# A change to a kernel

A Trainium2 kernel in raw Bass for eight cores. Each change is traced through the code before it is run; then its result is given, and at the end why.

## The inputs

From the reference program:

~~~python
D_MODEL = 1024
BATCH = 16
SEQ = 256
DEPTH = 2
DEC_BATCH = 4
DEC_SEQ = 1024
PAST_LEN = 512
GRID_W = 64
HEAD_DIM = 64
N_Q_HEADS = D_MODEL // 128
N_KV_HEADS = 2
GROUP = N_Q_HEADS // N_KV_HEADS
WINDOW = 128
ATTN_BLOCK = 128
ROPE_THETA = 10000.0
ROPE_AXIS_DIM = HEAD_DIM // 2
LRU_WIDTH = D_MODEL // 2
LRU_BLOCKS = 8
LRU_BLOCK_DIM = LRU_WIDTH // LRU_BLOCKS
LRU_CONV = 4
LRU_C = 8.0
CONF_WIDTH = D_MODEL // 2
CONF_CONV = 31
N_BRANCH = 3
BRANCH_WIDTH = D_MODEL // 2
Q_WIDTH = N_Q_HEADS * HEAD_DIM
KV_WIDTH = N_KV_HEADS * HEAD_DIM
IN_WIDTH = Q_WIDTH + 2 * KV_WIDTH + LRU_WIDTH + 2 * CONF_WIDTH
IN_SPLITS = (Q_WIDTH, Q_WIDTH + KV_WIDTH, Q_WIDTH + 2 * KV_WIDTH, Q_WIDTH + 2 * KV_WIDTH + LRU_WIDTH)
D_FF = 2816
FFN_CONV = 3
N_MOD = 6
ALPHA = (2 * DEPTH) ** 0.25
BETA = (8 * DEPTH) ** -0.25
LN_EPS = 1e-5
NEG_INF = -1e30
def setup_inputs(seed: int = 0) -> dict:
    key = jax.random.key(seed)
    ks = iter(jax.random.split(key, 48))
    f32 = jnp.float32
    def nrm(shape, scale):
        return jax.random.normal(next(ks), shape, f32) * scale
    u = jax.random.uniform(next(ks), (DEPTH, 2, LRU_WIDTH), f32, 0.9, 0.999)
    a_base = u ** (1.0 / LRU_C)
    lru_lambda = jnp.log(a_base) - jnp.log1p(-a_base)
    D = D_MODEL
    return {
        'x_prompt': nrm((BATCH, SEQ, D), 1.0),
        'x_sample': nrm((DEC_BATCH, DEC_SEQ, D), 1.0),
        'cache_k': nrm((DEC_BATCH, DEPTH, PAST_LEN, N_KV_HEADS, HEAD_DIM), 1.0),
        'cache_v': nrm((DEC_BATCH, DEPTH, PAST_LEN, N_KV_HEADS, HEAD_DIM), 1.0),
        'state_lru': nrm((DEC_BATCH, DEPTH, 2, LRU_WIDTH), 0.5),
        'c': nrm((DEC_BATCH, D), 1.0),
        'c_ctx': nrm((D,), 1.0),
        'w_mod': nrm((DEPTH, D, N_MOD * D), 0.5 * D ** -0.5),
        'b_mod': nrm((DEPTH, N_MOD * D), 0.01),
        'w_in': nrm((DEPTH, D, IN_WIDTH), D ** -0.5),
        'attn_sink': nrm((DEPTH, N_Q_HEADS), 1.0),
        'lru_conv_w': nrm((DEPTH, LRU_CONV, LRU_WIDTH), LRU_CONV ** -0.5),
        'lru_conv_b': nrm((DEPTH, LRU_WIDTH), 0.02),
        'lru_wa': nrm((DEPTH, 2, LRU_BLOCKS, LRU_BLOCK_DIM, LRU_BLOCK_DIM), LRU_BLOCK_DIM ** -0.5),
        'lru_ba': nrm((DEPTH, 2, LRU_WIDTH), 0.02),
        'lru_wx': nrm((DEPTH, 2, LRU_BLOCKS, LRU_BLOCK_DIM, LRU_BLOCK_DIM), LRU_BLOCK_DIM ** -0.5),
        'lru_bx': nrm((DEPTH, 2, LRU_WIDTH), 0.02),
        'lru_lambda': lru_lambda,
        'conf_dw_w': nrm((DEPTH, CONF_CONV, CONF_WIDTH), CONF_CONV ** -0.5),
        'conf_dw_b': nrm((DEPTH, CONF_WIDTH), 0.02),
        'conf_ln_g': 1.0 + nrm((DEPTH, CONF_WIDTH), 0.02),
        'conf_ln_b': nrm((DEPTH, CONF_WIDTH), 0.02),
        'w_branch': nrm((DEPTH, N_BRANCH, BRANCH_WIDTH, D), BRANCH_WIDTH ** -0.5),
        'w_merge': nrm((DEPTH, D, N_BRANCH * D), D ** -0.5),
        'b_merge': nrm((DEPTH, N_BRANCH * D), 0.02),
        'w_out': nrm((DEPTH, D, D), BETA * D ** -0.5),
        'ln1_g': 1.0 + nrm((DEPTH, D), 0.02),
        'ln1_b': nrm((DEPTH, D), 0.02),
        'ffn_w_up': nrm((DEPTH, D, 2 * D_FF), D ** -0.5),
        'ffn_conv_w': nrm((DEPTH, FFN_CONV, 2 * D_FF), FFN_CONV ** -0.5),
        'ffn_conv_b': nrm((DEPTH, 2 * D_FF), 0.02),
        'ffn_w_down': nrm((DEPTH, D_FF, D), BETA * D_FF ** -0.5),
        'ln2_g': 1.0 + nrm((DEPTH, D), 0.02),
        'ln2_b': nrm((DEPTH, D), 0.02),
    }
~~~

## The kernel

This version passes the check below. Parts that the changes do not touch are left out, as marked.

~~~python
from contextlib import ExitStack
import itertools
import numpy as np
import concourse.bass as bass
import concourse.mybir as mybir
from concourse.bass_utils import run_bass_kernel_spmd
F32 = mybir.dt.float32
BF16 = mybir.dt.bfloat16
AF = mybir.ActivationFunctionType
ALU = mybir.AluOpType
D = 1024
T = 1024
DEPTH = 2
# ... lines 14 to 21 left out
NSLOT = 4
# ... lines 23 to 34 left out
WIN_CHUNKS = ["kA", "v", "q0", "q1", "q2", "q3", "xb0", "xb1", "xb2", "xb3",
# ... lines 36 to 53 left out
def weight_tiles():
    names = []
    for l in range(DEPTH):
        if l == 0:
            names += [(("mod", 0, j), 8, 512) for j in range(4)]
        names += [(("win", l, j), 8, WIN_TILES[j][1]) for j in range(3)]
        names += [(("mod", l, j), 8, 512) for j in range(4, 12)]
        names += [(("win", l, 3), 8, 512), (("win", l, 4), 8, 512)]
        for n in range(8):
            names += [(("mg", l, n), 24, 128), (("br", l, n), 12, 128)]
            if l + 1 < DEPTH and 2 <= n < 6:
                names += [(("mod", l + 1, n - 2), 8, 512)]
# ... lines 66 to 69 left out
    for name, kc, ncols in names:
        own = name[0] != "mod" and name[:2] != ("win", 0)
# ... lines 72 to 91 left out
        self.ins = ins
    def then_inc(self, sig, event):
        sig.mark(event)
        if self.ins is not None:
            self.ins.then_inc(sig.sem, sig.step)
# ... lines 97 to 100 left out
    def wait_ge(self, sig, event):
        if self.e is None:
            return
        v = sig.value[event]
        if self.seen.get(sig, 0) < v:
            self.e.wait_ge(sig.sem, v)
            self.seen[sig] = v
    def matmul(self, out, lhsT, rhs, start, stop):
        return Ins(self.e and self.e.matmul(out, lhsT, rhs, start=start, stop=stop))
    def transpose(self, out, in_, identity):
        return Ins(self.e and self.e.transpose(out=out, in_=in_, identity=identity))
    def activation(self, out, in_, func, **kw):
        return Ins(self.e and self.e.activation(out=out, in_=in_, func=func, **kw))
# ... lines 114 to 121 left out
    def tensor_copy(self, out, in_):
        return Ins(self.e and self.e.tensor_copy(out=out, in_=in_))
# ... lines 124 to 131 left out
class Banks:
    def __init__(self):
        self.of = {}
# ... lines 135 to 138 left out
    def turn(self):
        b = self.i % 7
        self.i += 1
        return b
# ... lines 143 to 146 left out
    def turn8(self):
        b = self.i % 8
        self.i += 1
        return b
    def take(self, group, b):
        before = self.held.get(b)
        self.held[b] = group
        self.of[group] = b
        return before
def build_program():
# ... lines 157 to 173 left out
    ident_d = din("ident", [128, 128])
# ... lines 175 to 184 left out
    xT = sb("xT", [128, 8, T], F32)
    hT = sb("hT", [128, 8, T], BF16)
    wsl = sb("wsl", [128, NSLOT, SLOT_ELEMS], BF16)
    ident = sb("ident", [128, 128], F32)
# ... lines 189 to 196 left out
    modT = sb("modT", [128, DEPTH, 48], F32)
    der = sb("der", [128, 32], F32)
# ... lines 199 to 211 left out
    attnT = sb("attnT", [128, 4, T], BF16)
    lruT = sb("lruT", [128, 4, T], BF16)
# ... lines 214 to 225 left out
    psum = es.enter_context(nc.psum_tensor("ps", [128, 8, 512], F32))
# ... lines 227 to 234 left out
    def af32(off, shape):
        n = int(np.prod(shape[1:]))
        return shaped(arena[0:shape[0], off // 4:off // 4 + n], shape[1:])
    def abf(off, shape):
        n = int(np.prod(shape[1:]))
        return shaped(arena_b[0:shape[0], off // 2:off // 2 + n], shape[1:])
    def halves(ap):
        return ap.rearrange("p (s t) -> p s t", s=2)
    def by_flag(ap):
        return bass.broadcast_tensor_aps(ap, flag[:, 0:1].rearrange("p (a b) -> p a b", a=1))
    def segs(ap):
        return ap.rearrange("p (s t) -> p s t", s=NSEG)
    def tsl(th):
        return slice(th * 512, (th + 1) * 512)
# ... lines 249 to 255 stand in the diff
    NPT = 6
    pt = [abf(16384 + i * 2048, [128, 2, 512]) for i in range(NPT)]
    kraw = af32(16384, [128, T])
    vraw = af32(20480, [128, T])
    vaug = abf(28672, [128, 4, 8, 128])
    cvaug = abf(36864, [128, 4, 4, 128])
    ktok = af32(40960, [128, 8, 128])
    vtok = af32(45056, [128, 8, 128])
    ckf = af32(49152, [128, 4, 128])
    cksf = af32(51200, [128, 4, 128])
    rsh = (af32(14336, [128, 512]), af32(55296, [128, 512]))
    rt1 = (af32(53248, [128, 512]), af32(57344, [128, 512]))
    rd = af32(57344, [128, 512])
    ob = af32(59392, [128, 512])
    xl = [af32(i * 4096, [128, T]) for i in range(2)]
    xlb = abf(8192, [128, T])
    w4 = [abf(10240, [128, 32, 32]), confT2[:, 2 * NSEG * UPP:2 * NSEG * UPP + 1024].rearrange("p (a b) -> p a b", a=32)]
    Ib = [[af32(12288 + (2 * i + d) * 4096, [128, T]) for d in range(2)] for i in range(2)]
    Ab = [af32(28672 + d * 4096, [128, T]) for d in range(2)]
    Sb = [af32(36864 + d * 4096, [128, T]) for d in range(2)]
    cvo = af32(45056, [128, 4, T])
    mergeT = abf(0, [128, 8, T])
    s01 = af32(16384, [128, 2, 2, 512])
    s2 = af32(24576, [128, 4, 512])
    m01 = af32(32768, [128, 4, 512])
    mtmp = af32(40960, [128, 2, 512])
    gtail = abf(0, [128, 2, T])
    gl = abf(4096, [128, 2, T])
    gt_ = af32(8192, [128, 2, T])
    dnw = abf(16384, [128, 4, NFF, 128])
    vt = af32(53248, [128, 2, T])
    taps = (gt_, vt)
    cmean, crstd, csq, ccv = af32(4096, [128, T]), af32(8192, [128, T]), abf(0, [128, 2, T]), abf(12288, [128, 2, T])
    mean2 = af32(38912, [128, 2, 512])
    rstd2 = af32(43008, [128, 2, 512])
    sq2 = abf(47104, [128, 3, 512])
    cv2 = abf(50176, [128, 3, 512])
    YT = [af32(o, [128, 1024]) for o in (4096, 8192, 12288, 53248, 57344, 16384, 20480, 24576)]
    def gTc(c):
        if c < 4:
            return lruT[:, c, :]
        if c < 8:
            return confT[:, c - 4, :]
        if c < 12:
            return attnT[:, c - 8, :]
# ... lines 301 to 306 left out
    wpos = {tile[0]: i for i, tile in enumerate(wtiles)}
    def slot_view(s, kc, ncols):
        return wsl[:, s, 0:kc * ncols].rearrange("p (k n) -> p k n", k=kc)
    def weight_source(kind, l, j, kc, ncols, off):
        if kind == "mod":
# ... lines 312 to 317 left out
    def wview(name):
        i = wpos[name]
        return slot_view(i % NSLOT, *wtiles[i][1:3])
# ... lines 321 to 324 left out
    ld = {n: sig("ld_" + n, 16) for n in ("ident", "vecs", "cond", "flag", "h0", "ropec", "ropes", "mask", "lruw", "stk")}
    xin_in = [sig("xin%d" % i, 16) for i in range(8)]
    w_in = [sig("w_in%d" % i, 16) for i in range(NSLOT)]
# ... lines 328 to 334 left out
    grp = sig("grp")
    pv_done = sig("pv_done")
    ln_sum = sig("ln_sum")
    by_act = sig("by_act")
    by_dve = sig("by_dve")
# ... lines 340 to 343 left out
    h_ok = sig("h_ok")
# ... lines 345 to 382 left out
    banks = Banks()
# ... lines 384 to 386 left out
    def PG(group):
        return psum[:, banks.of[group], :]
    def PG2(group):
        b = banks.of[group]
# ... lines 391 to 396 left out
    for c in range(4):
        for th in range(2):
            tl = [("ctx", kc, 0, 0) for kc in range(4)] + [("band",) + bt for bt in band_tiles(th)]
            for ti, t_ in enumerate(tl):
                att_tiles.append((c, th, ti, len(tl), t_))
# ... lines 402 to 407 left out
    def pe_bank(pe, group, b):
        before = banks.take(group, b)
        if before in by_act.value:
            pe.wait_ge(by_act, before)
        if before in by_dve.value:
            pe.wait_ge(by_dve, before)
        return PB(b)
    def pe_pair_at(pe, group, b0):
        for b in (b0, b0 + 1):
            before = banks.held.get(b)
            if before in by_act.value:
                pe.wait_ge(by_act, before)
            if before in by_dve.value:
                pe.wait_ge(by_dve, before)
            banks.held[b] = group
        banks.of[group] = b0
        return psum[:, b0:b0 + 2, :]
    def pe_weights(pe, name):
        i = wpos[name]
        pe.wait_ge(w_in[i % NSLOT], i)
        return wview(name)
    def pe_mod(pe, l, j, n4s=range(4)):
        wv = pe_weights(pe, ("mod", l, j))
        pe.wait_ge(scond_ok, 0)
        if n4s[0] == 0 and j == 0:
            pe_bank(pe, ("mod", l, "A"), MODB)
        elif n4s[0] == 0 and j == 4:
            pe_bank(pe, ("mod", l, "B"), MODB)
        ps = PB(MODB)
# ... lines 437 to 441 left out
        if n4s[-1] == 3:
            ins.then_inc(grp, ("mod", l, j))
            w_end[wpos[("mod", l, j)]] = ("mod", l, j)
    def pe_win(pe, l, cname, ths=(0, 1), turn=banks.turn):
        col = WIN_CHUNKS.index(cname) * 128
        j = [i for i, (c0, n_) in enumerate(WIN_TILES) if c0 <= col < c0 + n_][0]
        off = col - WIN_TILES[j][0]
        wv = pe_weights(pe, ("win", l, j))
        for th in ths:
            ps = pe_bank(pe, ("win", l, cname, th), turn())
            for kc in range(8):
                pe.wait_ge(h_ok, (l, 0, kc, th))
# ... lines 454 to 462 stand in the diff
                pe.wait_ge(by_act, ("win", l, "kA" if name == "k" else "v", th))
                ps = pe_bank(pe, ("tok", l, name, th), banks.turn8())
                for q in range(4):
                    blk = th * 4 + q
                    ins = pe.transpose(ps[:, q * 128:(q + 1) * 128], raw[:, blk * 128:(blk + 1) * 128], ident[:])
                ins.then_inc(grp, ("tok", l, name, th))
        for vi, (sig_, src) in enumerate(((ck_in, ckf), (cks_in, cksf))):
            pe.wait_ge(sig_, l)
            ps = pe_bank(pe, ("ck", l, vi), banks.turn8())
            for kc in range(4):
                ins = pe.transpose(ps[:, kc * 128:(kc + 1) * 128], src[:, kc, :], ident[:])
            ins.then_inc(grp, ("ck", l, vi))
    def pe_scores(pe, l, gi):
        c, th, ti, ntl, (kind, kb, jl, jh) = att_tiles[gi]
        g = c // 2
        pe.wait_ge(rot_ok, (l, "q%d" % c, th))
        ps = pe_pair_at(pe, ("S", l, gi), 2 * (gi % 2))
        ver = [0 if e_ == g else 1 for e_ in range(2)]
        own = [slice(64 * e_, 64 * e_ + 64) for e_ in range(2)]
        if kind == "ctx":
            pe.wait_ge(by_act, ("ck", l, 1))
            for e_ in range(2):
                ins = pe.matmul(ps[:, e_, :], ckT[own[e_], ver[e_], kb * 128:(kb + 1) * 128], qT[own[e_], c, tsl(th)],
                                start=True, stop=True)
        else:
            pe.wait_ge(rot_ok, (l, "kA", 1))
            pe.wait_ge(ld["mask"], 0)
# ... lines 490 to 497 left out
    def pe_values(pe, l, gi):
        c, th, ti, ntl, (kind, kb, jl, jh) = att_tiles[gi]
# ... lines 500 to 508 left out
        for e_ in range(2):
            group = ("O", l, c, th, e_)
            if ti == 0:
                pe_bank(pe, group, 4 + (2 * (c * 2 + th) + e_) % 3)
            vv = cvaug[:, g * 2 + e_, kb, :] if kind == "ctx" else vaug[:, g * 2 + e_, kb, :]
            ins = pe.matmul(PG(group)[:, q0:q1], vv, pt[gi % NPT][:, e_, 0:q1 - q0], start=(ti == 0), stop=(ti == ntl - 1))
            ins.then_inc(pv_done, (l, gi, e_))
    def pe_attn(pe, l):
        for gi in range(NT + LAG):
# ... lines 518 to 522 left out
            if gi == NT:
                banks.i = 0
# ... lines 525 to 527 left out
    def pe_pair(pe, group):
        return pe_pair_at(pe, group, 2 * banks.turn4())
    def pe_local_conv(pe, l, c):
        ps = pe_pair(pe, ("lc", l, c))
# ... lines 532 to 534 left out
        for th in range(2):
# ... lines 536 to 539 left out
    def pe_gates(pe, l, c):
        pe.wait_ge(ld["lruw"], l)
        pe.wait_ge(xlb_ok if c else xl_ok, (l, c))
        for d, gt in GATES:
            ps = pe_pair(pe, ("gt", l, c, d, gt))
            for th in range(2):
                ins = pe.matmul(ps[:, th, :], lruw[:, (d * 2 + gt) * 4 + c, :], xlb[:, tsl(th)], start=True, stop=True)
            ins.then_inc(grp, ("gt", l, c, d, gt))
    def pe_glu_in(pe, l, c):
        j = 3 + c // 2
        wv = pe_weights(pe, ("win", l, j))
        for i, name in enumerate(("a", "g")):
            off = (c % 2) * 256 + i * 128
            ps = pe_pair(pe, (name, l, c))
            for th in range(2):
                for kc in range(8):
                    ins = pe.matmul(ps[:, th, :], wv[:, kc, off:off + 128], hT[:, kc, tsl(th)], start=(kc == 0), stop=(kc == 7))
            ins.then_inc(grp, (name, l, c))
        w_end[wpos[("win", l, j)]] = ("g", l, c)
# ... lines 559 to 566 left out
        for th in range(2):
# ... lines 568 to 580 left out
    def pe_conf_sums(pe, l, c):
        if c == 0:
            for q in range(4):
                pe_bank(pe, ("cln", l, q), q)
# ... lines 585 to 587 left out
        for th in range(2):
            pe.matmul(PG(("cln", l, th)), onesb[:, :], ccv[:, c % 2, tsl(th)], start=(c == 0), stop=(c == 3))
            ins = pe.matmul(PG(("cln", l, 2 + th)), onesb[:, :], csq[:, c % 2, tsl(th)], start=(c == 0), stop=(c == 3))
        ins.then_inc(ln_sum, (l, "c", c))
    def pe_gate_in(pe, l, it, bank):
        n, th = it // 2, it % 2
        wg = pe_weights(pe, ("mg", l, n))
        for b in range(3):
            ps = pe_bank(pe, ("G", l, it, b), bank())
            for kc in range(8):
                ins = pe.matmul(ps, wg[:, b * 8 + kc, :], hT[:, kc, tsl(th)], start=(kc == 0), stop=(kc == 7))
            ins.then_inc(grp, ("G", l, it, b))
        w_end[wpos[("mg", l, n)]] = ("G", l, n * 2 + 1, 2)
    def pe_branch(pe, l, it, b, bank):
        n, th = it // 2, it % 2
# ... lines 603 to 609 left out
        src = (attnT, lruT, confT)[b]
        ps = pe_bank(pe, ("P", l, it, b), bank())
        for kc in range(4):
            ins = pe.matmul(ps, wb[:, 4 * b + kc, :], src[:, kc, tsl(th)], start=(kc == 0), stop=(kc == 3))
        ins.then_inc(grp, ("P", l, it, b))
        w_end[wpos[("br", l, n)]] = ("P", l, n * 2 + 1, 2)
    def pe_merge(pe, l):
# ... lines 617 to 633 left out
        pe_bank(pe, ("fin", l), 4)
        pe.transpose(PB(4)[0:32, 0:128], fin[:, :], ident[:]).then_inc(grp, ("fin", l))
        banks.i = 0
        for it in range(4):
            pe_branch(pe, l, it, 2, banks.turn)
        for it in range(4, 16):
            pe_gate_in(pe, l, it, banks.turn)
            for b in range(3):
                pe_branch(pe, l, it, b, banks.turn)
            if l + 1 < DEPTH and it % 2 == 1 and it < 12:
                pe_mod(pe, l + 1, (it - 5) // 2)
    def pe_sums(pe, l, tag, th, n):
        idx = th * 8 + n
        if n == 0:
            for q in range(2):
                pe_bank(pe, ("ln", l, tag, th, q), 4 + 2 * th + q)
        pe.wait_ge(consts, "ones")
        pe.wait_ge(ln_act, (l, tag, "copy", idx))
        pe.matmul(PG(("ln", l, tag, th, 0)), onesb[:, :], cv2[:, idx % 3, :], start=(n == 0), stop=(n == 7))
        pe.matmul(PG(("ln", l, tag, th, 1)), onesb[:, :], sq2[:, idx % 3, :], start=(n == 0),
                  stop=(n == 7)).then_inc(ln_sum, (l, tag, idx))
    def pe_out(pe, l):
        for idx in range(16 + LN_LAG):
            if idx < 16:
                th, n = idx // 8, idx % 8
                wv = pe_weights(pe, ("out", l, n // 4))
                pe.wait_ge(by_dve, ("P", l, 14 + th, 2))
                ps = pe_bank(pe, ("out", l, n, th), idx % 4)
                for kc in range(8):
                    ins = pe.matmul(ps, wv[:, kc, (n % 4) * 128:(n % 4 + 1) * 128], mergeT[:, kc, tsl(th)],
                                    start=(kc == 0), stop=(kc == 7))
                ins.then_inc(grp, ("out", l, n, th))
                w_end[wpos[("out", l, n // 4)]] = ("out", l, n, 1)
            if idx >= LN_LAG:
                pe_sums(pe, l, "1", (idx - LN_LAG) // 8, (idx - LN_LAG) % 8)
    def pe_up(pe, l, i, hv, th):
# ... lines 670 to 673 left out
        ps = PG2(group)
        co = hv * 256 + (i % 2) * 128
        for kc in range(8):
            pe.wait_ge(h_ok, (l, 1, kc, th))
            ins = pe.matmul(ps[:, th, :], wv[:, kc, co:co + 128], hT[:, kc, tsl(th)], start=(kc == 0), stop=(kc == 7))
        if th == 1:
            ins.then_inc(grp, group)
            w_end[wpos[("up", l, i // 2)]] = group
    def pe_ffn(pe, l):
        for th in range(2):
# ... lines 684 to 690 left out
        banks.i = 0
    def pe_dn_part(pe, l, th, n, k0, k1):
# ... lines 693 to 698 left out
        if k0 == 0:
            pe_bank(pe, group, (th * 8 + n) % 4)
        for kc in range(k0, k1):
            pe.wait_ge(gate_ok, (l, kc))
            ins = pe.matmul(PG(group), wv[:, kc, :], gTc(kc)[:, tsl(th)], start=(kc == 0), stop=(kc == NFF - 1))
        if k1 == NFF:
            ins.then_inc(grp, group)
            if n >= 4:
                w_end[wpos[("dn", l, n)]] = group
    def pe_yt(pe, tb, b0):
        for half in range(2):
            pe.wait_ge(xn_ok, (DEPTH - 1, "2", 7, tb // 4))
            ps = pe_bank(pe, ("yt", tb, half), b0 + half)
            for q in range(4):
                ins = pe.transpose(ps[:, q * 128:(q + 1) * 128], xT[:, half * 4 + q, tb * 128:(tb + 1) * 128], ident[:])
            ins.then_inc(grp, ("yt", tb, half))
    def pe_dn(pe, l):
        for n in range(3):
            pe_dn_part(pe, l, 0, n, 0, NFF - 2)
        for idx in range(16 + LN_LAG):
            if idx < 3:
                pe_dn_part(pe, l, 0, idx, NFF - 2, NFF)
            elif idx < 16:
                pe_dn_part(pe, l, idx // 8, idx % 8, 0, NFF)
            if idx >= LN_LAG:
                pe_sums(pe, l, "2", (idx - LN_LAG) // 8, (idx - LN_LAG) % 8)
            if l == DEPTH - 1 and idx in YT_AT:
                for tb in YT_AT[idx]:
# ... lines 727 to 741 stand in the diff
                    pe_mod(pe, 0, j)
            pe_attn_in(pe, l)
            pe_attn(pe, l)
            pe_lru(pe, l)
            pe_merge(pe, l)
            pe_out(pe, l)
            pe_ffn(pe, l)
            pe_dn(pe, l)
        for tb in range(4, 8):
            pe_yt(pe, tb, 2 * (tb % 2))
    def act_squares(act, l, tag, kind, th, n):
        idx = th * 8 + n
        act.wait_ge(by_dve, (kind, l, n, th))
        if idx >= 3:
            act.wait_ge(ln_sum, (l, tag, idx - 3))
        act.activation(sq2[:, idx % 3, :], xT[:, n, tsl(th)], AF.Square).then_inc(ln_act, (l, tag, "sq", idx))
        act.activation(cv2[:, idx % 3, :], xT[:, n, tsl(th)], AF.Copy).then_inc(ln_act, (l, tag, "copy", idx))
    def act_mean(act, l, tag, th):
        ps = PG(("ln", l, tag, th, 0))
        act.wait_ge(ln_sum, (l, tag, th * 8 + 7))
        act.activation(rstd2[:, th, :], ps, AF.Square, scale=1.0 / D).then_inc(ln_act, (l, tag, "msq", th))
        act.activation(mean2[:, th, :], ps, AF.Copy, scale=1.0 / D).then_inc(by_act, ("ln", l, tag, th, 0))
    def act_rstd(act, l, tag, th):
# ... lines 765 to 767 left out
        act.activation(rstd2[:, th, :], rstd2[:, th, :], AF.Exp, scale=-0.5).then_inc(ln_act, (l, tag, "rstd", th))
    def act_h(act, l, tag, th, c):
        act.wait_ge(ln_dve, (l, tag, "z", th, c))
        z = xT[:, c, tsl(th)]
        if tag == "2" and l + 1 == DEPTH:
            act.activation(z, z, AF.Identity, bias=V(l, "l2b", c, 1), scale=V(l, "l2g", c, 1)).then_inc(xn_ok, (l, tag, c, th))
# ... lines 774 to 776 left out
        act.activation(hT[:, c, tsl(th)], z, AF.Identity, bias=gb[:, part, 1, c:c + 1],
                       scale=gb[:, part, 0, c:c + 1]).then_inc(h_ok, (l if part else l + 1, part, c, th))
    def act_x(act, l, tag, c):
        act.wait_ge(h_ok, (l, 1, c, 1) if tag == "1" else (l + 1, 0, c, 1))
        g, b_ = ("l1g", "l1b") if tag == "1" else ("l2g", "l2b")
        act.activation(xT[:, c, :], xT[:, c, :], AF.Identity, bias=V(l, b_, c, 1), scale=V(l, g, c, 1)).then_inc(xn_ok, (l, tag, c))
    def act_yt(act, tb):
        act.wait_ge(grp, ("yt", tb, 0))
        act.activation(YT[tb][:, 0:512], PG(("yt", tb, 0)), AF.Copy).then_inc(by_act, ("yt", tb, 0))
# ... lines 786 to 799 left out
                for tb in YT_AT.get(n + 8, ()):
                    act_yt(act, tb)
        act_mean(act, l, tag, 1)
        act_rstd(act, l, tag, 1)
        for c in range(8):
            act_h(act, l, tag, 1, c)
    def act_prepare(act):
        for l in range(DEPTH):
            act.activation(derl[:, l, 8:16], V(l, "llam", 0, 8), AF.Exp, scale=-1.0).then_inc(pre_act, (l, "exp"))
            act.activation(esink[:, l, :], V(l, "sink", 0, 8), AF.Exp).then_inc(pre_act, (l, "sink"))
# ... lines 810 to 823 stand in the diff
        act.wait_ge(grp, ("win", l, "v", th))
# ... lines 825 to 830 stand in the diff
        for th in range(2):
            act_attn_in(act, l, th)
        for name, tok in (("k", ktok), ("v", vtok)):
            for th in range(2):
                group = ("tok", l, name, th)
                act.wait_ge(grp, group)
                act.activation(tok[:, th * 4:(th + 1) * 4, :], PG(group).rearrange("p (q t) -> p q t", q=4),
                               AF.Copy).then_inc(by_act, group)
        for vi in range(2):
            act.wait_ge(grp, ("ck", l, vi))
            act.activation(ckT[:, vi, :], PG(("ck", l, vi)), AF.Copy).then_inc(by_act, ("ck", l, vi))
        for gi in range(NT):
# ... lines 843 to 847 left out
            if kind == "ctx":
                act.wait_ge(consts, "ctxb")
                act.activation(pt[gi % NPT], ps, AF.Exp, scale=0.125, bias=ctxb[:, 0:1]).then_inc(by_act, ("S", l, gi))
            else:
                n = (jh - jl + 1) * 128
                act.activation(pt[gi % NPT][:, :, 0:n], ps[:, :, 0:n], AF.Exp, scale=0.125).then_inc(by_act, ("S", l, gi))
    def act_xl(act, l, c):
# ... lines 855 to 857 left out
        act.activation(two(xl[c % 2]), PG2(("lc", l, c)), AF.Identity, bias=V(l, "lcb", c, 1)).then_inc(by_act, ("lc", l, c))
    def act_lru_gates(act, l, c):
        act.wait_ge(pre_dve, "half")
        for d, gt in GATES:
# ... lines 862 to 871 left out
            act.activation(two(dst), PG2(group), AF.Tanh, bias=derl[:, l, o:o + 1], scale=0.5).then_inc(by_act, group)
    def act_decay(act, l, c):
        act.wait_ge(pre_dve, "lam")
        for d in range(2):
# ... lines 876 to 879 left out
            act.activation(Ab[d], Sb[d], AF.Exp, bias=clh, scale=clh).then_inc(exp_ok, (l, c, d))
            act.wait_ge(exp_ok, (l, c, d))
            act.activation(Sb[d], Ab[d], AF.Square).then_inc(sqr_ok, (l, c, d))
    def act_glu_gate(act, l, c):
        act.wait_ge(grp, ("g", l, c))
        act.activation(two(cvo[:, c, :]), PG2(("g", l, c)), AF.Tanh, scale=0.5).then_inc(by_act, ("g", l, c))
    def act_root(act, l, c):
        for d in range(2):
            act.wait_ge(sqr_ok, (l, c, d))
            act.activation(Sb[d], Sb[d], AF.Sqrt, bias=0.25, scale=-0.25).then_inc(root_ok, (l, c, d))
    def act_conv_out(act, l, c):
        act.wait_ge(grp, ("cc", l, c))
        act.activation(two(cvo[:, c, :]), PG2(("cc", l, c)), AF.Identity, bias=V(l, "cb", c, 1)).then_inc(by_act, ("cc", l, c))
    def act_lru(act, l):
# ... lines 894 to 897 left out
        act.activation(xlb, xl[0], AF.Copy).then_inc(xl_ok, (l, 0))
# ... lines 899 to 905 left out
    def act_conf_square(act, l, c):
        act.wait_ge(by_dve if c < 3 else by_act, ("cc", l, c))
# ... lines 908 to 911 left out
    def act_gate(act, l, it):
        n = it // 2
        for b in range(3):
            act.wait_ge(grp, ("G", l, it, b))
            if b < 2:
                if it >= 2:
                    act.wait_ge(by_dve, ("P", l, it - 2, b))
                dst = s01[:, it % 2, b, :]
            else:
                if it >= 4:
                    act.wait_ge(by_dve, ("P", l, it - 4, 2))
                dst = s2[:, it % 4, :]
            act.activation(dst, PG(("G", l, it, b)), AF.Tanh, bias=hbm[:, l, b * 8 + n:b * 8 + n + 1],
                           scale=0.5).then_inc(by_act, ("G", l, it, b))
    def act_merge(act, l):
# ... lines 927 to 935 left out
        for th in range(2):
            ps = PG(("cln", l, th))
            act.wait_ge(ln_sum, (l, "c", 3))
            act.activation(crstd[:, tsl(th)], ps, AF.Square, scale=inv).then_inc(ln_act, (l, "c", "msq", th))
            act.activation(cmean[:, tsl(th)], ps, AF.Copy, scale=inv).then_inc(by_act, ("cln", l, th))
# ... lines 941 to 944 left out
        act.activation(crstd, crstd, AF.Exp, scale=-0.5).then_inc(ln_act, (l, "c", "rstd"))
        act_gate(act, l, 3)
        for c in range(4):
            act.wait_ge(ln_dve, (l, "c", "norm", c))
            act.activation(confT[:, c, :], cvo[:, c, :], AF.Silu, bias=V(l, "clb", c, 1),
                           scale=V(l, "clg", c, 1)).then_inc(conf_ok, (l, c))
# ... lines 951 to 953 left out
        act.activation(fint[:, :], PG(("fin", l))[0:32, 0:128], AF.Copy).then_inc(by_act, ("fin", l))
# ... lines 955 to 958 left out
    def act_ffn(act, l):
        for i in range(NFF + 1):
            if i < NFF:
                if i >= 2:
                    act.wait_ge(gate_ok, (l, i - 2))
                for hv in range(2):
                    act.wait_ge(grp, ("up", l, i, hv))
                    act.activation(two(taps[hv][:, i % 2, :]), PG2(("up", l, i, hv)), AF.Identity, bias=V(l, "fcb", hv * 22 + i, 1),
                                   scale=V(l, "fcw", 44 + hv * 22 + i, 1)).then_inc(centre, (l, i, hv))
            if i >= 1:
                c = i - 1
                act.wait_ge(by_dve, ("up", l, c, 0))
                if c >= 2:
                    act.wait_ge(gate_ok, (l, c - 2))
                act.activation(gl[:, c % 2, :], gt_[:, c % 2, :], AF.Gelu_apprx_tanh).then_inc(gelu_ok, (l, c))
                if 1 <= c <= 8:
                    act_x(act, l, "1", c - 1)
    def act_program(act):
        act.wait_ge(ld["ident"], 0)
        act.activation(identb[:], ident[:], AF.Copy).then_inc(identb_ok, 0)
        act.wait_ge(ld["cond"], 0)
# ... lines 980 to 990 stand in the diff
            act_merge(act, l)
            act_proj_ln(act, l, "1", "out")
            act_ffn(act, l)
            act_proj_ln(act, l, "2", "dn")
        for tb in range(4, 8):
            act_yt(act, tb)
    def dve_mod_a(dve, l):
        dve.wait_ge(grp, ("mod", l, 3))
        dve.tensor_tensor(modT[:, l, 0:16], PB(MODB)[:, 0:16], V(l, "bmod", 0, 16), ALU.add).then_inc(by_dve, ("mod", l, "A"))
        dve.wait_ge(by_dve, ("mod", l, "A"))
        dve.tensor_scalar(der[:, 0:8], modT[:, l, 8:16], 1.0, ALU.add).then_inc(mod_ok, (l, "A"))
        if l > 0:
            dve.wait_ge(mod_ok, (l, "A"))
            dve.tensor_tensor(gb[:, 0, 0, :], der[:, 0:8], V(l - 1, "l2g", 0, 8), ALU.mult)
            dve.tensor_tensor(gb[:, 0, 1, :], der[:, 0:8], V(l - 1, "l2b", 0, 8), ALU.mult).then_inc(mod_ok, (l, "bs"))
            dve.wait_ge(mod_ok, (l, "bs"))
            dve.tensor_tensor(gb[:, 0, 1, :], gb[:, 0, 1, :], modT[:, l, 0:8], ALU.add).then_inc(mod_ok, (l, "gb"))
    def dve_mod_b(dve, l):
        dve.wait_ge(grp, ("mod", l, 11))
        dve.tensor_tensor(modT[:, l, 16:48], PB(MODB)[:, 16:48], V(l, "bmod", 16, 32), ALU.add).then_inc(by_dve, ("mod", l, "B"))
        dve.wait_ge(by_dve, ("mod", l, "B"))
        dve.tensor_scalar(der[:, 8:16], modT[:, l, 16:24], 0.5 / ALPHA, ALU.mult)
        dve.tensor_scalar(der[:, 24:32], modT[:, l, 40:48], 1.0 / ALPHA, ALU.mult)
        dve.tensor_scalar(der[:, 16:24], modT[:, l, 32:40], 1.0, ALU.add).then_inc(mod_ok, (l, "sc2"))
        dve.wait_ge(mod_ok, (l, "sc2"))
        dve.tensor_tensor(gb[:, 1, 0, :], der[:, 16:24], V(l, "l1g", 0, 8), ALU.mult)
        dve.tensor_tensor(gb[:, 1, 1, :], der[:, 16:24], V(l, "l1b", 0, 8), ALU.mult).then_inc(mod_ok, (l, "bs2"))
        dve.wait_ge(mod_ok, (l, "bs2"))
        dve.tensor_tensor(gb[:, 1, 1, :], gb[:, 1, 1, :], modT[:, l, 24:32], ALU.add).then_inc(mod_ok, (l, "B"))
    def dve_prepare(dve):
# ... lines 1021 to 1023 left out
        for l in range(DEPTH):
            dve.tensor_scalar(derl[:, l, 16:32], V(l, "lba", 0, 16), 0.5, ALU.mult)
            dve.tensor_scalar(hbm[:, l, :], V(l, "bm", 0, 24), 0.5, ALU.mult).then_inc(pre_dve, "half")
# ... lines 1027 to 1033 left out
    def dve_rope(dve, l, name, th):
        group = ("win", l, name, th)
        t1, sh = rt1[th], rsh[th]
        if name == "kA":
            src = kraw[:, tsl(th)]
            dve.wait_ge(by_act, group)
        else:
            src = PG(group)
            dve.wait_ge(grp, group)
        dve.stream_shuffle(sh, src, SWAP16).then_inc(rope_ok, (l, name, th, "shuffle"))
        dve.tensor_tensor(t1, src, ropec[:, tsl(th)], ALU.mult).then_inc(by_dve, group)
        dve.wait_ge(rope_ok, (l, name, th, "shuffle"))
        dve.tensor_tensor(sh, sh, ropes[:, tsl(th)], ALU.mult).then_inc(rope_ok, (l, name, th, "sin"))
        dve.wait_ge(by_dve, group)
        dve.wait_ge(rope_ok, (l, name, th, "sin"))
        if name == "kA":
            dve.tensor_tensor(kT[0:64, 1, tsl(th)], t1[64:128, :], sh[64:128, :], ALU.add)
            dve.tensor_tensor(kT[64:128, 1, tsl(th)], t1[0:64, :], sh[0:64, :], ALU.add)
            dve.tensor_tensor(kT[:, 0, tsl(th)], t1, sh, ALU.add).then_inc(rot_ok, (l, name, th))
# ... lines 1053 to 1064 stand in the diff
        dve.tensor_scalar(xbpad[:, :, 0:3, SEG + 2:SEG + 3], xbpad[:, :, 1:4, 2:3], flag[:, 0:1], ALU.mult).then_inc(xbh_ok, l)
        gi = -1
        for c in range(4):
            for th in range(2):
                gi += 4 + len(band_tiles(th))
                dve.wait_ge(pre_act, (l, "sink"))
                if (c, th) == (3, 1):
                    dve_mod_b(dve, l)
                if (c, th) != (0, 0):
                    dve.wait_ge(attn_ok, (l, c if th else c - 1, 1 - th))
                for e_ in range(2):
# ... lines 1076 to 1078 left out
                    ps = PG(group)
                    dve.wait_ge(pv_done, (l, gi, e_))
                    dve.tensor_scalar(rd[own, :], ps[oth, :], esink[own, l, 2 * c + e_:2 * c + e_ + 1], ALU.add).then_inc(rd_ok, (l, c, th, e_))
                    dve.tensor_copy(ob[own, :], ps[own, :]).then_inc(by_dve, group)
# ... lines 1083 to 1085 left out
                dve.wait_ge(by_dve, ("O", l, c, th, 1))
                dve.tensor_tensor(attnT[:, c, tsl(th)], ob, rd, ALU.mult).then_inc(attn_ok, (l, c, th))
# ... lines 1088 to 1095 left out
    def dve_glu(dve, l, c):
# ... lines 1097 to 1101 left out
        dve.scalar_tensor_tensor(u[:, :, 15:15 + SEG], segs(cvo[:, c, :]), 1.0, PGS(("a", l, c)), ALU.add,
                                 ALU.mult).then_inc(by_dve, ("a", l, c))
        dve.wait_ge(by_dve, ("a", l, c))
# ... lines 1105 to 1128 left out
    def dve_lru(dve, l):
        dve.wait_ge(ld["h0"], 0)
        if l > 0:
            dve.wait_ge(grp, ("fin", l - 1))
        for c in range(4):
# ... lines 1134 to 1140 left out
            dve.tensor_tensor(lruT[:, c, :], Ib[c % 2][0], Ib[c % 2][1], ALU.add).then_inc(lru_ok, (l, c))
            if c > 0:
                dve_conv_out(dve, l, c - 1)
    def dve_conv_out(dve, l, c):
        dve.wait_ge(grp, ("cc", l, c))
        dve.tensor_scalar(two(cvo[:, c, :]), PG2(("cc", l, c)), V(l, "cb", c, 1), ALU.add).then_inc(by_dve, ("cc", l, c))
    def dve_conf_copy(dve, l, c):
        dve.wait_ge(by_dve if c < 3 else by_act, ("cc", l, c))
# ... lines 1149 to 1151 left out
    def dve_conf_var(dve, l):
        for th in range(2):
            r_ = crstd[:, tsl(th)]
            dve.wait_ge(ln_act, (l, "c", "msq", th))
            dve.scalar_tensor_tensor(r_, PG(("cln", l, 2 + th)), 1.0 / 512, r_, ALU.mult,
                                     ALU.subtract).then_inc(by_dve, ("cln", l, 2 + th))
            dve.wait_ge(by_dve, ("cln", l, 2 + th))
# ... lines 1159 to 1167 left out
    def dve_gated(dve, l, it, b):
# ... lines 1169 to 1177 left out
        if b == 2:
            dve.scalar_tensor_tensor(dst, gate, 1.0, PG(("P", l, it, b)), ALU.add, ALU.mult).then_inc(m2_ok, (l, it))
            dve.wait_ge(m2_ok, (l, it))
            dve.wait_ge(m01_ok, (l, it))
            dve.tensor_tensor(mergeT[:, it // 2, tsl(it % 2)], m01[:, it % 4, :], dst, ALU.add).then_inc(by_dve, ("P", l, it, 2))
        else:
            dve.scalar_tensor_tensor(dst, gate, 1.0, PG(("P", l, it, b)), ALU.add, ALU.mult).then_inc(by_dve, ("P", l, it, b))
        if b == 1:
            dve.wait_ge(by_dve, ("P", l, it, 1))
# ... lines 1187 to 1212 left out
    def dve_residual(dve, l, kind, gcol, n, th):
# ... lines 1214 to 1219 left out
        dve.scalar_tensor_tensor(xT[:, n, tsl(th)], PG((kind, l, n, th)), der[:, gcol + n:gcol + n + 1],
                                 xT[:, n, tsl(th)], ALU.mult, ALU.add).then_inc(by_dve, (kind, l, n, th))
    def dve_var(dve, l, tag, th):
        r_ = rstd2[:, th, :]
        dve.wait_ge(ln_act, (l, tag, "msq", th))
        dve.scalar_tensor_tensor(r_, PG(("ln", l, tag, th, 1)), 1.0 / D, r_, ALU.mult,
                                 ALU.subtract).then_inc(by_dve, ("ln", l, tag, th, 1))
        dve.wait_ge(by_dve, ("ln", l, tag, th, 1))
        dve.tensor_scalar(r_, r_, 0.0, ALU.max, EPS_F, ALU.add).then_inc(ln_dve, (l, tag, "var", th))
    def dve_centre(dve, l, tag, th, c):
        z = xT[:, c, tsl(th)]
# ... lines 1231 to 1233 left out
    def dve_scale(dve, l, tag, th, c):
        z = xT[:, c, tsl(th)]
# ... lines 1236 to 1238 left out
    def dve_yt(dve, tb):
        dve.wait_ge(grp, ("yt", tb, 1))
        dve.tensor_copy(YT[tb][:, 512:1024], PG(("yt", tb, 1))).then_inc(by_dve, ("yt", tb, 1))
# ... lines 1242 to 1263 left out
    def dve_ffn(dve, l):
        dve.wait_ge(pre_dve, "fcwf")
        for i in range(NFF + 1):
            if i < NFF:
                for hv in range(2):
# ... lines 1269 to 1271 left out
                    dve.scalar_tensor_tensor(y[:, :, 1:SEG], ps[:, :, 0:SEG - 1], V(l, "fcw", o, 1), y[:, :, 1:SEG], ALU.mult, ALU.add)
                    dve.scalar_tensor_tensor(y[:, 1:4, 0:1], ps[:, 0:3, SEG - 1:SEG], fcwf[:, l, 0, hv, i:i + 1], y[:, 1:4, 0:1],
                                             ALU.mult, ALU.add).then_inc(vtap, (l, i, hv, 0))
                    dve.wait_ge(vtap, (l, i, hv, 0))
                    dve.scalar_tensor_tensor(y[:, 0:3, SEG - 1:SEG], ps[:, 1:4, 0:1], fcwf[:, l, 1, hv, i:i + 1], y[:, 0:3, SEG - 1:SEG],
                                             ALU.mult, ALU.add)
                    dve.scalar_tensor_tensor(y[:, :, 0:SEG - 1], ps[:, :, 1:SEG], V(l, "fcw", 88 + o, 1), y[:, :, 0:SEG - 1],
                                             ALU.mult, ALU.add).then_inc(by_dve, group)
    def dve_program(dve):
        dve.memset(onesb[:], 1.0).then_inc(consts, "ones")
        dve.wait_ge(ld["flag"], 0)
# ... lines 1283 to 1292 stand in the diff
            dve_lru(dve, l)
            dve_merge(dve, l)
            dve_proj_ln(dve, l, "out", 8, "1")
            dve_ffn(dve, l)
            dve_proj_ln(dve, l, "dn", 24, "2")
        for tb in range(4, 8):
            dve_yt(dve, tb)
    def pool_weights(pool, upto):
        while pool.tile <= min(upto, len(wtiles) - 1):
            i = pool.tile
            if i >= NSLOT:
                pool.wait_ge(grp, w_end.get(i - NSLOT))
            (kind, l, j), kc, ncols, off = wtiles[i]
            pool.dma_start(slot_view(i % NSLOT, kc, ncols), weight_source(kind, l, j, kc, ncols, off)).then_inc(w_in[i % NSLOT], i)
            pool.tile = i + 1
    def pool_use(pool, name, ahead=NSLOT - 1):
        pool_weights(pool, wpos[name] + ahead)
    def pool_taps(pool, l, c):
        if c == 0:
            pool.wait_ge(pv_done, (l, NT - 1, 1))
            pool.wait_ge(ld["stk"], 0)
        if c >= 2:
            pool.wait_ge(grp, ("cc", l, c - 2))
        eye, taps_ = bass.broadcast_tensor_aps(stk[:, :].rearrange("p (a b) -> p a b", a=1),
                                               V(l, "cw", 32 * c, 32).rearrange("p (a b) -> p a b", b=1))
        pool.tensor_tensor(w4[c % 2], eye, taps_, ALU.mult).then_inc(w4_ok, (l, c))
    def pool_lru(pool, l):
        pool_use(pool, ("win", l, 3))
        pool_taps(pool, l, 0)
        pool_taps(pool, l, 1)
        pool_use(pool, ("win", l, 4))
        pool_taps(pool, l, 2)
        pool_taps(pool, l, 3)
# ... lines 1326 to 1336 stand in the diff
            if l > 0:
                pool.wait_ge(grp, ("fin", l - 1))
            pool.dma_start(lruw[:], lruw_d[l]).then_inc(ld["lruw"], l)
            pool.wait_ge(h_ok, (l, 0, 7, 1))
            for e_ in range(2):
                pool.memset(cvaug[:, e_::2, :, 64 - 64 * e_:128 - 64 * e_], 1.0).then_inc(ones_ok, (l, "ctx", e_))
            for e_ in range(2):
                pool.memset(vaug[:, e_::2, :, 64 - 64 * e_:128 - 64 * e_], 1.0).then_inc(ones_ok, (l, "band", e_))
            pool.memset(xbpad[:, :, 0, 0:2], 0.0).then_inc(pads, (l, "xb", 0))
            pool.memset(xbpad[:, :, 3, SEG + 2:SEG + 3], 0.0).then_inc(pads, (l, "xb", 1))
# ... lines 1347 to 1357 left out
            for j in range(3):
                pool_use(pool, ("win", l, j))
            pool_use(pool, ("mod", l, 4))
# ... lines 1361 to 1367 left out
            for j in range(5, 12):
                pool_use(pool, ("mod", l, j))
            pool_lru(pool, l)
            for n in range(8):
                pool_use(pool, ("mg", l, n))
                pool_use(pool, ("br", l, n), NSLOT - 2)
            for j in range(2):
                pool_use(pool, ("out", l, j))
            for c in range(NFF):
                if c % 2 == 0:
                    pool_use(pool, ("up", l, c // 2))
                if c % 4 == 2 and c < 16:
                    pool.wait_ge(by_dve, ("P", l, 15, 2))
                    pool.dma_start(dnw[:, c // 4, :, :], weight_source("dn", l, c // 4, NFF, 128, DN_OFF[(l, c // 4)])).then_inc(dnw_in, (l, c // 4))
                pool.wait_ge(gelu_ok, (l, c))
                pool.wait_ge(by_dve, ("up", l, c, 1))
                pool.tensor_tensor(gTc(c), vt[:, c % 2, :], gl[:, c % 2, :], ALU.mult).then_inc(gate_ok, (l, c))
            for n in range(4, 8):
                pool_use(pool, ("dn", l, n))
    def sp_program(sp):
        sp.dma_start(ident[:], ident_d).then_inc(ld["ident"], 0)
        sp.dma_start(vecs[:], vecs_d.rearrange("l p n -> p l n")).then_inc(ld["vecs"], 0)
        sp.dma_start(condt[:], cond_d).then_inc(ld["cond"], 0)
        sp.dma_start(flag[:], flag_d).then_inc(ld["flag"], 0)
# ... lines 1392 to 1397 stand in the diff
            sp.dma_start(ckf, ck_d[l].rearrange("(k p) n -> p k n", p=128)).then_inc(ck_in, l)
            sp.dma_start(cksf[:, :, 0:64], ck_d[l][:, 64:128].rearrange("(k p) n -> p k n", p=128)).then_inc(cks_in, l)
            sp.dma_start(cksf[:, :, 64:128], ck_d[l][:, 0:64].rearrange("(k p) n -> p k n", p=128)).then_inc(cks_in, l)
            sp.wait_ge(by_act, ("tok", l, "k", 1))
            sp.dma_start(nk_d[l].rearrange("(b p) n -> p b n", p=128), ktok).then_inc(st_k, l)
            sp.wait_ge(by_act, ("tok", l, "v", 1))
            sp.dma_start(nv_d[l].rearrange("(b p) n -> p b n", p=128), vtok).then_inc(st_v, l)
            for c in range(4):
                sp.wait_ge(uh_ok, (l, c))
                if c > 0:
                    sp.wait_ge(grp, ("cc", l, c - 1))
                n = NSEG * UPP - 3
                for g in range(4):
                    for s in range(4):
                        sp.dma_start(u4f[32 * s:32 * s + 32, g, 0:n],
                                     URAW[c % 2][32 * g:32 * g + 32, s:s + n]).then_inc(u4_in, (l, c, g, s))
            sp.wait_ge(by_act, ("fin", l))
            sp.dma_start(nh_d[l], fint[:, :]).then_inc(st_h, l)
        for tb in range(8):
            sp.wait_ge(by_act, ("yt", tb, 0))
            sp.wait_ge(by_dve, ("yt", tb, 1))
            sp.dma_start(y_d[tb * 128:(tb + 1) * 128, :], YT[tb]).then_inc(st_y[tb], 0)
        for l in range(DEPTH):
            sp.wait_ge(st_k, l)
            sp.wait_ge(st_v, l)
            sp.wait_ge(st_h, l)
        for tb in range(8):
            sp.wait_ge(st_y[tb], 0)
# ... lines 1426 to 1472 left out
    for th in range(2):
# ... lines 1474 to 1483 left out
def _weight_tile(mats, w_in_ext, name):
# ... lines 1485 to 1492 left out
    if kind == "win":
# ... lines 1494 to 1500 left out
def _prep_shared(inp):
    sh = {}
    w_in = np.asarray(inp["w_in"], np.float32)
# ... lines 1504 to 1524 left out
    sh["w_in_ext"] = np.ascontiguousarray(w_in[:, :, cols])
# ... lines 1526 to 1562 left out
    sh["ident"] = np.eye(128, dtype=np.float32)
# ... lines 1564 to 1586 left out
    for core in range(8):
# ... lines 1588 to 1625 left out
    for core in range(8):
# ... lines 1627 to 1638 left out
~~~

## The check

Each version is built for the chip and then run in the instruction-level simulator with its race detector on. The run must end, and the outputs must be finite and agree with the reference within bounds. A version can fail by a data race, a semaphore race, a deadlock, NaN or inf, wrong values, a read of memory that it has not written, or a refusal by the build. The simulator fills memory that was never written with NaN and refuses most reads of bytes that still belong to an earlier tile.

## Change 1, to the kernel above

~~~diff
--- before.py
+++ after.py
@@ -249,7 +249,9 @@
     def V(l, name, col=0, n=1):
         o = _VOFF[name] + col
         return vecs[:, l, o:o + n]
-    XIN = [af32(i * 4096, [128, 1024]) for i in range(8)]
+    XIN = [af32(i * 4096, [128, 1024]) for i in range(4)]
+    for t_ in (attnT, lruT):
+        XIN += [t_[:, 2 * i:2 * i + 2, :].rearrange("p c t -> p (c t)").bitcast(F32) for i in range(2)]
     qT = abf(0, [128, 4, T])
     kT = abf(8192, [128, 2, T])
     ckT = abf(12288, [128, 2, 512])
@@ -454,9 +456,21 @@
                 ins = pe.matmul(ps, wv[:, kc, off:off + 128], hT[:, kc, tsl(th)], start=(kc == 0), stop=(kc == 7))
             ins.then_inc(grp, ("win", l, cname, th))
         w_end[wpos[("win", l, j)]] = ("win", l, cname, 1)
+    def pe_xt(pe, tb):
+        for half in range(2):
+            pe.wait_ge(ld["ident"], 0)
+            pe.wait_ge(xin_in[tb], 0)
+            ps = pe_bank(pe, ("xt", tb, half), banks.turn8())
+            for q in range(4):
+                c = half * 4 + q
+                ins = pe.transpose(ps[:, q * 128:(q + 1) * 128], XIN[tb][:, c * 128:(c + 1) * 128], ident[:])
+            ins.then_inc(grp, ("xt", tb, half))
     def pe_attn_in(pe, l):
         for th in range(2):
             for cname in WIN_CHUNKS[:10]:
+                if l == 0 and th == 0 and cname == "xb2":
+                    for tb in range(4, 8):
+                        pe_xt(pe, tb)
                 pe_win(pe, l, cname, (th,), banks.turn8)
         for name, raw in (("k", kraw), ("v", vraw)):
             for th in range(2):
@@ -727,15 +741,8 @@
                     pe_yt(pe, tb, 4)
     def pe_program(pe):
         banks.again()
-        for tb in range(8):
-            for half in range(2):
-                pe.wait_ge(ld["ident"], 0)
-                pe.wait_ge(xin_in[tb], 0)
-                ps = pe_bank(pe, ("xt", tb, half), banks.turn())
-                for q in range(4):
-                    c = half * 4 + q
-                    ins = pe.transpose(ps[:, q * 128:(q + 1) * 128], XIN[tb][:, c * 128:(c + 1) * 128], ident[:])
-                ins.then_inc(grp, ("xt", tb, half))
+        for tb in range(4):
+            pe_xt(pe, tb)
         for l in range(DEPTH):
             if l == 0:
                 for j in range(4):
@@ -810,14 +817,17 @@
         for l in range(DEPTH):
             act.wait_ge(pre_dve, (l, "plus"))
             act.activation(derl[:, l, 0:8], derl[:, l, 8:16], AF.Ln).then_inc(pre_act, (l, "log"))
-    def act_first_h(act):
+    def act_xt(act, tb):
+        act.wait_ge(grp, ("xt", tb, 0))
+        act.activation(xT[:, 0:4, tb * 128:(tb + 1) * 128], PG(("xt", tb, 0)).rearrange("p (q t) -> p q t", q=4),
+                       AF.Copy).then_inc(by_act, ("xt", tb, 0))
+    def act_first_h(act, th):
         act.wait_ge(mod_ok, (0, "A"))
-        for th in range(2):
-            act.wait_ge(by_dve, ("xt", 4 * th + 3, 1))
-            act.wait_ge(by_act, ("xt", 4 * th + 3, 0))
-            for c in range(8):
-                act.activation(hT[:, c, tsl(th)], xT[:, c, tsl(th)], AF.Identity, bias=modT[:, 0, c:c + 1],
-                               scale=der[:, c:c + 1]).then_inc(h_ok, (0, 0, c, th))
+        act.wait_ge(by_dve, ("xt", 4 * th + 3, 1))
+        act.wait_ge(by_act, ("xt", 4 * th + 3, 0))
+        for c in range(8):
+            act.activation(hT[:, c, tsl(th)], xT[:, c, tsl(th)], AF.Identity, bias=modT[:, 0, c:c + 1],
+                           scale=der[:, c:c + 1]).then_inc(h_ok, (0, 0, c, th))
     def act_attn_in(act, l, th):
         act.wait_ge(grp, ("win", l, "kA", th))
         act.activation(kraw[:, tsl(th)], PG(("win", l, "kA", th)), AF.Copy).then_inc(by_act, ("win", l, "kA", th))
@@ -825,6 +835,10 @@
         act.activation(vraw[:, tsl(th)], PG(("win", l, "v", th)), AF.Copy).then_inc(by_act, ("win", l, "v", th))
         for c in range(4):
             group = ("win", l, "xb%d" % c, th)
+            if l == 0 and th == 0 and c == 2:
+                for tb in range(4, 8):
+                    act_xt(act, tb)
+                act_first_h(act, 1)
             act.wait_ge(grp, group)
             act.activation(xbpad[:, c, 2 * th:2 * th + 2, 2:2 + SEG], halves(PG(group)), AF.Copy).then_inc(by_act, group)
     def act_attn(act, l):
@@ -980,11 +994,9 @@
         act.activation(scond[:], condt[:], AF.Silu).then_inc(scond_ok, 0)
         act.wait_ge(ld["vecs"], 0)
         act_prepare(act)
-        for tb in range(8):
-            act.wait_ge(grp, ("xt", tb, 0))
-            act.activation(xT[:, 0:4, tb * 128:(tb + 1) * 128], PG(("xt", tb, 0)).rearrange("p (q t) -> p q t", q=4),
-                           AF.Copy).then_inc(by_act, ("xt", tb, 0))
-        act_first_h(act)
+        for tb in range(4):
+            act_xt(act, tb)
+        act_first_h(act, 0)
         for l in range(DEPTH):
             act_attn(act, l)
             act_lru(act, l)
@@ -1053,12 +1065,22 @@
         else:
             dve.tensor_tensor(qT[:, int(name[1]), tsl(th)], t1, sh, ALU.add).then_inc(rot_ok, (l, name, th))
         dve.wait_ge(rot_ok, (l, name, th))
+    def dve_xt(dve, tb):
+        dve.wait_ge(grp, ("xt", tb, 1))
+        dve.tensor_copy(xT[:, 4:8, tb * 128:(tb + 1) * 128],
+                        PG(("xt", tb, 1)).rearrange("p (q t) -> p q t", q=4)).then_inc(by_dve, ("xt", tb, 1))
     def dve_attn(dve, l):
         dve.wait_ge(ld["ropec"], 0)
         dve.wait_ge(ld["ropes"], 0)
         for th in range(2):
             for name in ("kA", "q0", "q1", "q2", "q3"):
+                if l == 0 and th == 0 and name == "q3":
+                    for tb in range(4, 6):
+                        dve_xt(dve, tb)
                 dve_rope(dve, l, name, th)
+            if l == 0 and th == 0:
+                for tb in range(6, 8):
+                    dve_xt(dve, tb)
         dve.wait_ge(ld["flag"], 0)
         dve.wait_ge(by_act, ("win", l, "xb3", 1))
         dve.tensor_scalar(xbpad[:, :, 1:4, 0:2], xbpad[:, :, 0:3, SEG:SEG + 2], flag[:, 0:1], ALU.mult)
@@ -1283,10 +1305,8 @@
         dve.tensor_scalar(ctxb[:], flag[:], -1.0, ALU.add, -NEGM, ALU.mult).then_inc(consts, "ctxb")
         dve.wait_ge(ld["vecs"], 0)
         dve_prepare(dve)
-        for tb in range(8):
-            dve.wait_ge(grp, ("xt", tb, 1))
-            dve.tensor_copy(xT[:, 4:8, tb * 128:(tb + 1) * 128],
-                            PG(("xt", tb, 1)).rearrange("p (q t) -> p q t", q=4)).then_inc(by_dve, ("xt", tb, 1))
+        for tb in range(4):
+            dve_xt(dve, tb)
         dve_mod_a(dve, 0)
         for l in range(DEPTH):
             dve_attn(dve, l)
@@ -1326,11 +1346,12 @@
     def pool_program(pool):
         pool.tile = 0
         pool_weights(pool, NSLOT - 1)
+        pool_use(pool, ("mod", 0, 1))
         pool.dma_start(ropec[:], ropec_d).then_inc(ld["ropec"], 0)
         pool.dma_start(ropes[:], ropes_d).then_inc(ld["ropes"], 0)
+        for j in range(2, 4):
+            pool_use(pool, ("mod", 0, j))
         pool.dma_start(maskb[:], maskb_d).then_inc(ld["mask"], 0)
-        for j in range(4):
-            pool_use(pool, ("mod", 0, j))
         pool.wait_ge(identb_ok, 0)
         pool.wait_ge(ld["vecs"], 0)
         for l in range(DEPTH):
@@ -1392,6 +1413,9 @@
         sp.dma_start(h0t[:], h0_d).then_inc(ld["h0"], 0)
         sp.dma_start(stk[:], stk_d).then_inc(ld["stk"], 0)
         for tb in range(8):
+            if tb == 4:
+                first = wpos[("win", 0, 0)]
+                sp.wait_ge(w_in[first % NSLOT], first)
             sp.dma_start(XIN[tb], x_d[tb * 128:(tb + 1) * 128, :]).then_inc(xin_in[tb], 0)
         for l in range(DEPTH):
             sp.wait_ge(h_ok, (l, 0, 7, 1))
~~~

### Trace

1. Hunks in order.
   - `XIN` 4 to 7 become fp32 views of `attnT` and `lruT`; 0 to 3 keep arena bytes 0 to 16384.
   - `pe_xt` is added, with `turn8` banks; tiles 4 to 7 are transposed before chunk `xb2` of layer 0, th 0. `pe_program` keeps tiles 0 to 3.
   - ACT gains `act_xt`; `act_first_h` is split by half, and the second half moves into `act_attn_in` at c == 2.
   - DVE gains `dve_xt`: tiles 4, 5 before rope `q3`, tiles 6, 7 after it.
   - Pool issues weight tile 4 before `ropec`/`ropes`, and `maskb` after tiles 5 and 6.
   - SP waits for weight tile 4 before loading `XIN[4]`.

2. Shape of the new views. `attnT` is [128, 4, 1024] bf16. `t_[:, 2*i:2*i+2, :]` is 2 x 1024 x 2 = 4096 bytes per partition, contiguous, hence 1024 fp32, which is what `x_d[tb*128:(tb+1)*128, :]` supplies. Four views, tiles 4, 5 in `attnT` and 6, 7 in `lruT`, disjoint. `attnT` and `lruT` are created before the `XIN` line. The transpose sees fp32 input, fp32 identity and a fp32 bank, as for tiles 0 to 3. No space is added.

3. Is anything in `attnT` or `lruT` overwritten too early? The first printed write is `dve.tensor_tensor(attnT[:, c, tsl(th)], ...)`, after both rope passes; DVE has by then waited on `grp` for `("xt", 7, 1)`, the last transpose of all. `lruT` is written later on the same queue. PE waited on `xin_in[tb]` before reading, so DMA write, PE read and DVE write form a chain.

4. Does anything write arena 0 to 16384 while PE still reads `XIN[0..3]`? `qT`, `kT`, `ckT` and `rsh[0]` (14336 to 16384) lie there. The earliest is `stream_shuffle(sh, ...)` of `kA`, th 0, behind `by_act` of `("win", 0, "kA", 0)`. That ACT copy follows `grp` of a matmul issued after all eight early transposes. The Trainium skill's TensorE page says matmuls complete in program order, so the reads are over. `kraw` and `vraw` at 16384 no longer share bytes with any `XIN`.

5. Banks. Early transposes take `turn8` banks 0 to 7 from the start (`banks.again()` is not printed; a start at 0 is taken). Suspicion: bank 7 may be `MODB`, which `turn()` with `% 7` appears to avoid. `pe_mod` for j = 0 calls `pe_bank(pe, ("mod", l, "A"), MODB)`; `before` is `("xt", 3, 1)`, marked in `by_dve`, so PE waits for that copy. Next, i = 8: kA 0, v 1, q0 to q3 2 to 5, xb0 6, xb1 7. The last finds `("mod", 0, "A")` held and waits on `by_dve`, marked by the add in `dve_mod_a` that reads bank 7. No unread data is overwritten.

6. Late transposes, i = 16 to 23.
   - xt4: banks 0, 1, after kA (`by_act` and the rope's `by_dve`) and v (`by_act`).
   - xt5: banks 2, 3, after ropes q0, q1.
   - xt6: banks 4, 5, after ropes q2, q3.
   - xt7: banks 6, 7, after ACT's xb0, xb1.
   
   Could xt6 wait for rope q3 while DVE waits for xt6? DVE order is q2, xt4, xt5, q3, xt6, xt7; before q3 it only needs `("xt", 5, 1)`, which PE issues before xt6. No cycle. ACT order is kA, v, xb0, xb1, then `act_xt` 4 to 7; xb0 and xb1 are already copied when xt7 needs them.

7. Then xb2 th 0 takes bank 0 (held by xt4 half 0, `by_act`) and xb3 bank 1 (xt4 half 1, `by_dve`). For th 1, kA takes bank 2, v 3, q0 to q3 4 to 7, xb0 to xb3 0 to 3; every earlier holder is marked. The th 1 matmuls wait `h_ok (0, 0, kc, 1)`, which `act_first_h(act, 1)` supplies before ACT needs xb2. That function waits for `("xt", 7, 1)` and `("xt", 7, 0)`; both are reachable by step 6. The counter totals 8 + 20 + 8 + 6 = 42; formerly 16 + 20 + 6 = 42, so later phases see the same banks.

8. Event values. Each of `grp`, `by_act`, `by_dve`, `h_ok` is marked here by one engine in program order. DVE waiting on xt5 before q3 passes q3's smaller value; `seen` then skips that wait rightly, because q3's group precedes xt5 on PE.

9. Data of `xT`. Tiles 4 to 7 write columns 512 to 1023, while `act_first_h(0)` reads 0 to 511. The second half reads DVE's copies after `by_dve` of xt7, which implies xt4 to xt6. `der[:, 0:8]` and `modT[:, 0, 0:8]` are still valid: `dve_mod_b` writes `der` from column 8 and comes at (c, th) = (3, 1).

10. Pool. `weight_tiles` starts mod 0 to 3 (tiles 0 to 3), then win 0 to 2 (tiles 4 to 6). `pool_use(("mod", 0, 1))` means up to tile 4, waiting `w_end` of tile 0, `("mod", 0, 0)`. The loop j = 2, 3 issues tiles 5 and 6, after mod 1 and mod 2. Then Pool stops at `pool.wait_ge(h_ok, (l, 0, 7, 1))`, now later in time. Does that event need an unissued weight? It needs chunks kA to xb1 of th 0, all inside tiles 4 to 6. It does not. Nor does ACT's copy into `xbpad` wait on Pool's pads; columns 2 to 2 + SEG differ from the memset edges.

11. `ropec` and `ropes` now wait on mod 0, and DVE needs them only after `dve_mod_a`, so nothing feeds back. `maskb` is needed first in `pe_scores`.

12. SP. At tb == 4 `first` is 4, slot 0, the second increment, value 32. It needs tile 0 (16) and tile 4 (16). Tile 4 is issued only after PE used tile 0, and tile 8 only after tile 4 is consumed, so no other increment can fill 32. Pool reaches tile 4 through mod 0, which needs `XIN[0..3]`, cond and weights, none behind SP's wait. SP then loads tiles 4 to 7 and continues to its old `h_ok` wait.

13. Weighing. The riskiest new access is the DMA of `XIN[4..7]` into `attnT`/`lruT`; it closes by `pe.wait_ge(xin_in[tb], 0)` and DVE's `grp` wait in `dve_xt`. The tightest ordering, xt6 against rope q3, also closes. What remains is the unprinted bodies and the builder's acceptance of the widening `bitcast`. The forecast is a pass.

Verdict before the run: it passes the check (chance of passing: 90 in 100).

### Result

The version passed the check. It also gave the right result on a Trainium2 chip.

## Why change 1 passed

A near version failed with a data race:

~~~text
RaceCondition: Single-core race (core 0)
WRITE(sb_arena) without proper synchronization with prior op WRITE(sb_arena) that updates xin4 to 16, but this WRITE only waited on xin4 >= 0. The prior op is SDMA packets on HWDGE queue of SP (qSPDynamicHW) engines 0,1,2,3,4,5,6,7,8,9,10,11,12,13,14,15 (#10 on engine 0).
Prior Instruction I-12140 :  SP DMACopy out=[dt.float32@sb_arena_set+4096:[[15360, 128], [1, 1024]]] in=[dt.float32@x_set+524288:[[1024, 128], [1, 1024]]] queue=qSPDynamicHW mode=Copy oob_is_err=True cce_op=AluOpType.bypass single_packet=False ant_dge_precooked=True  update:S[xin4]+=16
[cut]
~~~

From that version to this one:

~~~diff
--- before.py
+++ after.py
@@ -250,5 +250,7 @@
         o = _VOFF[name] + col
         return vecs[:, l, o:o + n]
-    XIN = [af32(i * 4096, [128, 1024]) for i in range(8)]
+    XIN = [af32(i * 4096, [128, 1024]) for i in range(4)]
+    for t_ in (attnT, lruT):
+        XIN += [t_[:, 2 * i:2 * i + 2, :].rearrange("p c t -> p (c t)").bitcast(F32) for i in range(2)]
     qT = abf(0, [128, 4, T])
     kT = abf(8192, [128, 2, T])
~~~

The place most easily broken is the memory that receives `XIN[4]` to `XIN[7]`, since their transposes now run in the middle of the layer 0 input projections.

In the near version all eight buffers came from `af32(i * 4096, ...)`, so `XIN[4]` began at arena byte 16384, where `kraw = af32(16384, ...)` also starts; `XIN[5]` met `vraw` at 20480. The message fits: its prior op writes `sb_arena_set+4096` in fp32, byte 16384, and raises `xin4`. The second write is cut. It is likely ACT's copy of `("win", 0, "kA", 0)` into `kraw`, which waits for that matmul group, but PE issues the group before `pe_xt(pe, 4)` waits on `xin_in[4]`. Hence "only waited on xin4 >= 0".

In the kernel before the change the same overlap was safe because `pe_program` ran all eight tiles' transposes, each behind `xin_in`, ahead of any projection.

Here `for t_ in (attnT, lruT)` moves those four buffers out of the arena. The first printed `attnT` and `lruT` writes come on DVE after `dve_xt` has waited for `("xt", 7, 1)`, and PE waited for the DMA first. The deciding rule, from code and message: a reused buffer's new writer must be ordered after the old DMA.

The trace in hindsight. The forecast was right. Step 4 decided it by noting that `kraw` and `vraw` share no bytes with any `XIN`, and step 3 closed the new home through `xin_in` and the `grp` wait of `dve_xt`. One number is false: step 4 puts "`kraw` and `vraw` at 16384"; only `kraw` is there, `vraw` starts at 20480. The bank counts recount correctly: 8 + 20 + 8 + 6 = 42 against 16 + 20 + 6 = 42, and slot 0 reaches 32. Step 5 rested on guesses, that the counter starts at 0 and that `MODB` is bank 7. The pass settles that the build accepts the widening `bitcast`, and shows no bank fault from those unprinted lines.

To carry over. When a load and its reader are moved later, list every buffer that aliases the load's destination bytes and check that each alias's first writer is still ordered after that load and after its reader; in the near version the arena aliases `kraw` and `vraw` lost that order.
